# Reordering the end of the first block's neighbourhood attention, with the layer-norm statistics and leftover convolution taps, across TensorE, ScalarE and VectorE

A Trainium2 kernel in raw Bass, reviewed for correctness before it was run.

## The reference

~~~python
import jax, jax.numpy as jnp
from jax import lax
import numpy as np
D_MODEL = 1024
BATCH = 1
SEQ = 256
DEPTH = 1
GRID_W = 64
D_MIX = D_MODEL
D_CONV = D_MIX // 2
D_ATTN = D_MIX - D_CONV
HEAD_DIM = 64
N_HEADS = D_ATTN // HEAD_DIM
CONV_WIDTH = 31
NA_ROWS = 8
NA_COLS = 16
D_FF = -(-8 * D_MODEL // (3 * 256)) * 256
D_IN = 2 * D_CONV + 3 * D_ATTN
EPS = 1e-6
def rms_norm(x, g):
    xf = x.astype(jnp.float32)
    y = xf * lax.rsqrt(jnp.mean(xf * xf, axis=-1, keepdims=True) + EPS)
    return (y * g.astype(jnp.float32)).astype(x.dtype)
def layer_norm(x, g, b):
    xf = x.astype(jnp.float32)
    mu = jnp.mean(xf, axis=-1, keepdims=True)
    xc = xf - mu
    y = xc * lax.rsqrt(jnp.mean(xc * xc, axis=-1, keepdims=True) + EPS)
    return (y * g.astype(jnp.float32) + b.astype(jnp.float32)).astype(x.dtype)
def conformer_conv(a, gate, dw_kernel, dw_bias, ln_g, ln_b):
    u = a * jax.nn.sigmoid(gate)
    pad = CONV_WIDTH // 2
    y = lax.conv_general_dilated(
        u, dw_kernel[:, None, :], window_strides=(1,), padding=[(pad, pad)],
        dimension_numbers=("NWC", "WIO", "NWC"), feature_group_count=u.shape[-1])
    y = y + dw_bias
    y = layer_norm(y, ln_g, ln_b)
    return jax.nn.silu(y)
def neighbourhood_attention(q, k, v, rpb):
    B, S, H, Dh = q.shape
    rows = S // GRID_W
    kh = min(NA_ROWS, rows)
    kw = NA_COLS
    qg = q.reshape(B, rows, GRID_W, H, Dh)
    kg = k.reshape(B, rows, GRID_W, H, Dh)
    vg = v.reshape(B, rows, GRID_W, H, Dh)
    cols = jnp.arange(GRID_W)
    col_start = jnp.clip(cols - kw // 2, 0, GRID_W - kw)
    col_idx = col_start[:, None] + jnp.arange(kw)[None, :]
    col_bias_idx = col_idx - cols[:, None] + (NA_COLS - 1)
    scale = Dh ** -0.5
    def row_block(r):
        row_start = jnp.clip(r - kh // 2, 0, rows - kh)
        q_r = lax.dynamic_index_in_dim(qg, r, axis=1, keepdims=False)
        k_rows = lax.dynamic_slice_in_dim(kg, row_start, kh, axis=1)
        v_rows = lax.dynamic_slice_in_dim(vg, row_start, kh, axis=1)
        k_win = k_rows[:, :, col_idx]
        v_win = v_rows[:, :, col_idx]
        s = jnp.einsum("bqhd,brqchd->bhqrc", q_r, k_win,
                       preferred_element_type=jnp.float32) * scale
        row_bias_idx = row_start + jnp.arange(kh) - r + (NA_ROWS - 1)
        bias = rpb[:, row_bias_idx][:, :, col_bias_idx]
        s = s + jnp.transpose(bias, (0, 2, 1, 3))[None].astype(jnp.float32)
        p = jax.nn.softmax(s, axis=(-2, -1))
        return jnp.einsum("bhqrc,brqchd->bqhd", p.astype(v_win.dtype), v_win)
    out = lax.map(row_block, jnp.arange(rows))
    return jnp.moveaxis(out, 0, 1).reshape(B, S, H * Dh)
def first_inputs(seed: int = 0) -> dict:
    key = jax.random.key(seed)
    ks = jax.random.split(key, 16)
    f32 = jnp.float32
    n = lambda k, shape, s: (jax.random.normal(k, shape, f32) * s).astype(f32)
    return {
        "x": n(ks[0], (BATCH, SEQ, D_MODEL), 1.0),
        "norm1_g": 1.0 + n(ks[1], (DEPTH, D_MODEL), 0.02),
        "w_in": n(ks[2], (DEPTH, D_MODEL, D_IN), D_MODEL ** -0.5),
        "q_norm_g": 1.0 + n(ks[3], (DEPTH, HEAD_DIM), 0.02),
        "k_norm_g": 1.0 + n(ks[4], (DEPTH, HEAD_DIM), 0.02),
        "rpb": n(ks[5], (DEPTH, N_HEADS, 2 * NA_ROWS - 1, 2 * NA_COLS - 1), 0.1),
        "dw_kernel": n(ks[6], (DEPTH, CONV_WIDTH, D_CONV), CONV_WIDTH ** -0.5),
        "dw_bias": n(ks[7], (DEPTH, D_CONV), 0.02),
        "conv_ln_g": 1.0 + n(ks[8], (DEPTH, D_CONV), 0.02),
        "conv_ln_b": n(ks[9], (DEPTH, D_CONV), 0.02),
        "w_out": n(ks[10], (DEPTH, D_MIX, D_MODEL), D_MIX ** -0.5),
        "norm2_g": 1.0 + n(ks[11], (DEPTH, D_MODEL), 0.02),
        "w_gate": n(ks[12], (DEPTH, D_MODEL, D_FF), D_MODEL ** -0.5),
        "w_up": n(ks[13], (DEPTH, D_MODEL, D_FF), D_MODEL ** -0.5),
        "w_down": n(ks[14], (DEPTH, D_FF, D_MODEL), D_FF ** -0.5),
    }
def first_block(x, norm1_g, w_in, q_norm_g, k_norm_g, rpb, dw_kernel, dw_bias,
              conv_ln_g, conv_ln_b, w_out, norm2_g, w_gate, w_up, w_down):
    B, S, _ = x.shape
    splits = [D_CONV, 2 * D_CONV, 2 * D_CONV + D_ATTN, 2 * D_CONV + 2 * D_ATTN]
    for l in range(DEPTH):
        h = rms_norm(x, norm1_g[l])
        z = h @ w_in[l]
        a, gate, q, k, v = jnp.split(z, splits, axis=-1)
        conv_out = conformer_conv(a, gate, dw_kernel[l], dw_bias[l],
                                  conv_ln_g[l], conv_ln_b[l])
        q = rms_norm(q.reshape(B, S, N_HEADS, HEAD_DIM), q_norm_g[l])
        k = rms_norm(k.reshape(B, S, N_HEADS, HEAD_DIM), k_norm_g[l])
        v = v.reshape(B, S, N_HEADS, HEAD_DIM)
        attn_out = neighbourhood_attention(q, k, v, rpb[l])
        mix = jnp.concatenate([conv_out, attn_out], axis=-1)
        x = x + mix @ w_out[l]
        h = rms_norm(x, norm2_g[l])
        x = x + (jax.nn.silu(h @ w_gate[l]) * (h @ w_up[l])) @ w_down[l]
    return x
DEPTH_2 = 2
CHUNK = 64
ATTN_WIDTH = D_MODEL // 2
ATTN_HEADS = ATTN_WIDTH // HEAD_DIM
ROPE_DIM = HEAD_DIM // 4
ROPE_THETA = 500000.0
IDX_HEADS = 4
IDX_DIM = 64
IDX_SCALE = (IDX_DIM ** -0.5) * (IDX_HEADS ** -0.5)
TOPK_MAX = 256
QBLOCK = 64
CONV_WIDTH_2 = D_MODEL // 2
CONV_GROUPS = 8
CONV_K = 3
N_BRANCH = 2
MLP_HIDDEN = 4 * D_MODEL
PROJ_SIZES = (ATTN_WIDTH, ATTN_WIDTH, ATTN_WIDTH, IDX_HEADS * IDX_DIM, IDX_DIM, IDX_HEADS,
              CONV_WIDTH_2, CONV_WIDTH_2, CONV_WIDTH_2, N_BRANCH * D_MODEL)
IN_COLS = sum(PROJ_SIZES)
def rmsnorm(x, g):
    xf = x.astype(jnp.float32)
    y = xf * lax.rsqrt(jnp.mean(xf * xf, axis=-1, keepdims=True) + EPS)
    return (y * g.astype(jnp.float32)).astype(x.dtype)
def rope_tables(T):
    inv = 1.0 / (ROPE_THETA ** (jnp.arange(0, ROPE_DIM, 2, dtype=jnp.float32) / ROPE_DIM))
    ang = jnp.arange(T, dtype=jnp.float32)[:, None] * inv[None, :]
    return jnp.cos(ang), jnp.sin(ang)
def apply_partial_rope(x, cos, sin):
    half = ROPE_DIM // 2
    xr = x[..., :ROPE_DIM].astype(jnp.float32)
    x1, x2 = xr[..., :half], xr[..., half:]
    c = cos[None, :, None, :]
    s = sin[None, :, None, :]
    rot = jnp.concatenate([x1 * c - x2 * s, x2 * c + x1 * s], axis=-1)
    return jnp.concatenate([rot.astype(x.dtype), x[..., ROPE_DIM:]], axis=-1)
def dsa_attention(q, k, v, iq, ik, iw):
    B, T, H, Dh = q.shape
    topk = min(TOPK_MAX, T // 4)
    nblk = T // QBLOCK
    key_pos = jnp.arange(T)
    scale = Dh ** -0.5
    ikf = ik.astype(jnp.float32)
    def block(i):
        t0 = i * QBLOCK
        qb = lax.dynamic_slice_in_dim(q, t0, QBLOCK, axis=1)
        iqb = lax.dynamic_slice_in_dim(iq, t0, QBLOCK, axis=1).astype(jnp.float32)
        iwb = lax.dynamic_slice_in_dim(iw, t0, QBLOCK, axis=1).astype(jnp.float32)
        tpos = t0 + jnp.arange(QBLOCK)
        limit = (tpos // CHUNK + 1) * CHUNK
        admissible = key_pos[None, :] < limit[:, None]
        logits = jnp.einsum('bthd,bsd->bths', iqb, ikf)
        score = jnp.einsum('bths,bth->bts', jax.nn.relu(logits), iwb) * IDX_SCALE
        score = jnp.where(admissible[None], score, -jnp.inf)
        _, idx = lax.top_k(score, topk)
        valid = idx < limit[None, :, None]
        kg = jax.vmap(lambda kk, ii: kk[ii])(k, idx)
        vg = jax.vmap(lambda vv, ii: vv[ii])(v, idx)
        s = jnp.einsum('bthd,btkhd->bthk', qb, kg).astype(jnp.float32) * scale
        s = jnp.where(valid[:, :, None, :], s, -jnp.inf)
        p = jax.nn.softmax(s, axis=-1).astype(v.dtype)
        return jnp.einsum('bthk,btkhd->bthd', p, vg)
    out = lax.map(block, jnp.arange(nblk))
    return out.transpose(1, 0, 2, 3, 4).reshape(B, T, H * Dh)
def short_conv(xc, conv_w):
    T = xc.shape[1]
    xp = jnp.pad(xc, ((0, 0), (CONV_K - 1, 0), (0, 0)))
    out = xp[:, 0:T] * conv_w[0]
    for j in range(1, CONV_K):
        out = out + xp[:, j:j + T] * conv_w[j]
    return out
def second_inputs(seed: int = 0) -> dict:
    key = jax.random.key(seed)
    ks = jax.random.split(key, 12)
    f32 = jnp.float32
    x = jax.random.normal(ks[0], (BATCH, SEQ, D_MODEL), f32)
    norm_mix = 1.0 + 0.02 * jax.random.normal(ks[1], (DEPTH_2, D_MODEL), f32)
    w_in = jax.random.normal(ks[2], (DEPTH_2, D_MODEL, IN_COLS), f32) * D_MODEL ** -0.5
    conv_w = jax.random.normal(ks[3], (DEPTH_2, CONV_K, CONV_WIDTH_2), f32) * CONV_K ** -0.5
    w_attn_out = jax.random.normal(ks[4], (DEPTH_2, ATTN_WIDTH, D_MODEL), f32) * ATTN_WIDTH ** -0.5
    w_conv_out = jax.random.normal(ks[5], (DEPTH_2, CONV_WIDTH_2, D_MODEL), f32) * CONV_WIDTH_2 ** -0.5
    w_mix_out = jax.random.normal(ks[6], (DEPTH_2, D_MODEL, D_MODEL), f32) * D_MODEL ** -0.5
    norm_mlp = 1.0 + 0.02 * jax.random.normal(ks[7], (DEPTH_2, D_MODEL), f32)
    w_mlp_up = jax.random.normal(ks[8], (DEPTH_2, D_MODEL, MLP_HIDDEN), f32) * D_MODEL ** -0.5
    w_mlp_down = jax.random.normal(ks[9], (DEPTH_2, MLP_HIDDEN, D_MODEL), f32) * MLP_HIDDEN ** -0.5
    norm_final = 1.0 + 0.02 * jax.random.normal(ks[10], (D_MODEL,), f32)
    return {"x": x, "norm_mix": norm_mix, "w_in": w_in, "conv_w": conv_w,
            "w_attn_out": w_attn_out, "w_conv_out": w_conv_out, "w_mix_out": w_mix_out,
            "norm_mlp": norm_mlp, "w_mlp_up": w_mlp_up, "w_mlp_down": w_mlp_down,
            "norm_final": norm_final}
def second_block(x, norm_mix, w_in, conv_w, w_attn_out, w_conv_out, w_mix_out,
              norm_mlp, w_mlp_up, w_mlp_down, norm_final):
    B, T, D = x.shape
    cos, sin = rope_tables(T)
    offsets = np.cumsum(PROJ_SIZES)[:-1].tolist()
    for l in range(DEPTH_2):
        u = rmsnorm(x, norm_mix[l])
        proj = u @ w_in[l]
        q, k, v, iq, ik, iw, cB, cC, ch, g = jnp.split(proj, offsets, axis=-1)
        q = apply_partial_rope(q.reshape(B, T, ATTN_HEADS, HEAD_DIM), cos, sin)
        k = apply_partial_rope(k.reshape(B, T, ATTN_HEADS, HEAD_DIM), cos, sin)
        v = v.reshape(B, T, ATTN_HEADS, HEAD_DIM)
        iq = apply_partial_rope(iq.reshape(B, T, IDX_HEADS, IDX_DIM), cos, sin)
        ik = apply_partial_rope(ik[:, :, None, :], cos, sin)[:, :, 0, :]
        y_attn = dsa_attention(q, k, v, iq, ik, iw) @ w_attn_out[l]
        y_conv = (cB * short_conv(cC * ch, conv_w[l])) @ w_conv_out[l]
        gates = jax.nn.sigmoid(g.reshape(B, T, N_BRANCH, D))
        merged = gates[:, :, 0] * y_attn + gates[:, :, 1] * y_conv
        x = x + merged @ w_mix_out[l]
        u = rmsnorm(x, norm_mlp[l])
        x = x + jnp.square(jax.nn.relu(u @ w_mlp_up[l])) @ w_mlp_down[l]
    return rmsnorm(x, norm_final)
def setup_inputs(seed=0):
    out = dict(first_inputs(seed))
    for name, value in second_inputs(seed + 1).items():
        if name != "x":
            out[name + "_2"] = value
    return out
def reference(
    x, norm1_g, w_in, q_norm_g, k_norm_g, rpb, dw_kernel, dw_bias, conv_ln_g, conv_ln_b, w_out,
    norm2_g, w_gate, w_up, w_down, norm_mix_2, w_in_2, conv_w_2, w_attn_out_2, w_conv_out_2,
    w_mix_out_2, norm_mlp_2, w_mlp_up_2, w_mlp_down_2, norm_final_2,
):
    x = first_block(
        x, norm1_g, w_in, q_norm_g, k_norm_g, rpb, dw_kernel, dw_bias, conv_ln_g, conv_ln_b,
        w_out, norm2_g, w_gate, w_up, w_down,
    )
    return second_block(
        x, norm_mix_2, w_in_2, conv_w_2, w_attn_out_2, w_conv_out_2, w_mix_out_2, norm_mlp_2,
        w_mlp_up_2, w_mlp_down_2, norm_final_2,
    )
_drawn_inputs = setup_inputs
def setup_inputs(seed=0):
    import zlib
    import numpy as np
    out = dict(_drawn_inputs(seed))
    spreads = {}
    factors = {'q_norm_g': 5.871,
     'k_norm_g': 7.095,
     'conv_ln_g': 2.86,
     'conv_ln_b': 3.057,
     'norm_final_2': 23.686,
     'rpb': 7.03,
     'norm2_g': 4.217,
     'norm_mix_2': 3.178,
     'norm_mlp_2': 9.408}
    for name, (base, spread) in spreads.items():
        noise = np.random.default_rng([zlib.crc32(name.encode()), seed]).standard_normal(out[name].shape)
        drawn = base * np.exp(spread * noise) if base else spread * noise
        out[name] = __import__('jax').numpy.asarray(drawn.astype(out[name].dtype))
    for name, factor in factors.items():
        out[name] = (out[name] * factor).astype(out[name].dtype)
    return out
~~~

## The kernel before

This version passed the check below.

Parts that the change does not touch are left out, as marked.

~~~python
from contextlib import ExitStack, contextmanager
import numpy as np
import concourse.bass as bass
from concourse import mybir
F32 = mybir.dt.float32
F32R = mybir.dt.float32r
ALU = mybir.AluOpType
ACT = mybir.ActivationFunctionType
AX_X = mybir.AxisListType.X
P = 128
D = 1024
T = 256
NT = T // P
KD = D // P
HEADS, DH = 8, 64
DA = HEADS * DH
KA = DA // P
GRID_W, NA_ROWS, NA_COLS = 64, 8, 16
GRID_ROWS = T // GRID_W
TAPS = 31
RPB_COLS = 2 * NA_COLS - 1
HALF_W = GRID_W // NT
KEY_COLS = HALF_W + NA_COLS // 2
KEY_STEP = GRID_W - KEY_COLS
NKEYS = GRID_ROWS * KEY_COLS
BIAS_BACK = HALF_W - KEY_STEP
BIAS_RUN = (GRID_ROWS - 1) * RPB_COLS + KEY_COLS + BIAS_BACK
BIAS_ROW = BIAS_RUN + 1
SKEW_RUN = BIAS_RUN + (GRID_ROWS - 1) * RPB_COLS
PAD = TAPS // 2
D_FF = 2816
D_MLP = 4096
LAYERS = 2
IDX_HEADS = 4
CHUNK, TOPK = 64, 64
CONV_K = 3
ROPE_HALF = 8
EPS = 1e-6
SCALE = DH ** -0.5
IDX_SCALE = (64 ** -0.5) * (IDX_HEADS ** -0.5)
OUTSIDE = -1e30
NOT_ADMISSIBLE = -1e38
TAKEN = -3e38
COLS = 256
UNIT = 2048
RING, SPLIT = 6, 3
FF_BLOCKS, MLP_BLOCKS = D_FF // COLS, D_MLP // COLS
A_OUT, A_FF = 10, 14
A_UNITS = A_FF + 3 * FF_BLOCKS
L_CONV, L_ATTN, L_MIX, L_MLP = 22, 26, 30, 34
L_UNITS = L_MLP + 2 * MLP_BLOCKS
LOOPS = 5
IQ0, CB0, CC0, CH0, G0 = 1536, 1860, 2372, 2884, 3396
IDXW = CB0 - IQ0
L_TOKEN_COLS = [IQ0, 0, DA, 2 * DA]
L_COLS = [CC0, CC0 + 256, CH0, CH0 + 256, CB0, CB0 + 256] + [G0 + COLS * i for i in range(8)]
A_COLS = [512, 0, 768, 256]
A_TOKEN_COLS = [1024, 1536, 2048]
A_OUT_ROWS = [2, 3, 0, 1]
G_N1, G_N2, G_DWB, G_LNG, G_LNB, G_QG, G_KG, G_LAYER = 0, 8, 16, 20, 24, 28, 29, 30
LG_MIX, LG_MLP, LG_CONV, LG_N = 0, 8, 16, 28
G_N = G_LAYER + LAYERS * LG_N
L_FIRST = 8
A_TOKENS, A_FEATURES = 3, 4
L_TOKENS = L_FIRST // 2
L_FEAT = L_CONV - L_FIRST
POOL_LINKS = 23
SHIFTS = 4
SHIFT_CH = P // SHIFTS
TAP_SETS = (TAPS + SHIFTS - 1) // SHIFTS
SHIFTED = SHIFTS * (TAP_SETS - 1) + T
GROUPS = KA * SHIFTS
HALF_GROUPS = GROUPS // 2
DVE_SETS = 4
DVE_TAPS = 2 * DVE_SETS * SHIFTS
TAPS_AT = (0, 0, 5, 6, 4, 8, 0, 0, 0, 0)
WARM_START = 6
QUARTERS = ((0, 0), (1, 0), (0, 1), (1, 1))
FINAL = ((0, 0), (0, 1), (1, 0), (1, 1))
class Unit:
    def __init__(self, st, turns=0):
        self.st, self.turns = st, turns
        self.slot, self.buf = st % RING, st % SPLIT
        self.landed = 16 * (st // RING + 1) + 16 * turns
    def upto(self, back=0):
        return self.st - back + 1 + RING * self.turns
class Chain:
    def __init__(self, eng, sem):
        self.eng, self.sem, self.n, self.run = eng, sem, 0, 0
    def link(self, ins):
        self.n += 1
        ins.then_inc(self.sem, 1)
        self.eng.wait_ge(self.sem, self.n + self.run)
    def link_apart(self, ins, scratch):
        self.link(ins)
        self.eng.memset(scratch, 0.0)
    @contextmanager
    def loop(self, turns, per):
        with self.eng.Fori(0, turns) as i:
            n, run = self.n, self.run
            self.run = run + per * i
            yield i
            assert self.n - n == per, (self.n - n, per)
            self.n, self.run = n + per * turns, run
def build(nc, d):
    w_in = d["w_in"][0].rearrange("(k p) n -> p k n", p=P)
    w_out = d["w_out"][0].rearrange("(k p) n -> p k n", p=P)
    w_gate = d["w_gate"][0].rearrange("(k p) n -> p k n", p=P)
    w_up = d["w_up"][0].rearrange("(k p) n -> p k n", p=P)
    w_down = d["w_down"][0].rearrange("(k p) n -> p k n", p=P)
    def per_layer(name):
        return d[name].rearrange("l (k p) n -> p l k n", p=P)
    skewed = bass.AP(tensor=d["skew"].tensor, offset=0,
                     ap=[[HALF_W * SKEW_RUN, HEADS], [SKEW_RUN, HALF_W], [1, SKEW_RUN]])
    half_cu = T + 2 * PAD + 1
    rows_cu = 2 * half_cu
    scratch = [bass.AP(tensor=d["skew"].tensor, offset=at, ap=[[rows_cu, P], [half_cu, 2], [1, half_cu]])
               for at in (HEADS * HALF_W * SKEW_RUN, HEADS * HALF_W * SKEW_RUN + P * rows_cu)]
    w_in2, w_attn2, w_conv2 = per_layer("w_in_2"), per_layer("w_attn_out_2"), per_layer("w_conv_out_2")
    w_mix2, w_mup2, w_mdown2 = per_layer("w_mix_out_2"), per_layer("w_mlp_up_2"), per_layer("w_mlp_down_2")
    with ExitStack() as ctx:
        def sb(name, shape, dt=F32):
            return ctx.enter_context(nc.sbuf_tensor(name, shape, dt))
        def sem(name):
            return ctx.enter_context(nc.semaphore(name))
        raw = sb("raw", [P, RING, UNIT])
        whi = sb("whi", [P, SPLIT, UNIT], F32R)
        wlo = sb("wlo", [P, SPLIT, UNIT], F32R)
        x = sb("x", [P, NT, D])
        xn = sb("xn", [P, 4, 512])
        uhl = sb("uhl", [P, KD, 2 * T], F32R)
        mhi = sb("mhi", [P, KD, T], F32R)
        mlo = sb("mlo", [P, KD, T], F32R)
        big = sb("big", [P, 16, T])
        qtok = sb("qtok", [P, NT, DA])
        ktok = sb("ktok", [P, NT, DA])
        vtok = sb("vtok", [P, NT, DA])
# ... lines 138 to 198 left out
        acc = [ctx.enter_context(nc.psum_tensor(f"acc{i}", [P, 512], F32)) for i in range(4)]
        wide = [ctx.enter_context(nc.psum_tensor(f"wide{i}", [P, 2, 512], F32)) for i in range(2)]
        col = [wide[i // 2][:, i % 2, :] for i in range(4)]
        S_BANK, O_BANK = (acc[0], acc[1]), acc[3]
        MU, VAR, CONV_BANK = col[1], col[2], (acc[2], acc[3], col[2], col[0])
# ... lines 204 to 263 left out
        conv_ps = sem("conv_ps")
        conv_sb = sem("conv_sb")
        ln_mu = sem("ln_mu")
        ln_sum = sem("ln_sum")
# ... lines 268 to 468 left out
        def _(pe):
# ... lines 470 to 630 left out
            def grid_scores(p):
# ... lines 632 to 639 left out
                for t in range(NT):
                    for e in range(2):
# ... lines 642 to 645 left out
                        if t == NT - 1:
                            mm.then_inc(s_ps, 1)
            def turn_probs(a, h):
                pe.wait_ge(p_ok, HEADS * a + h + 1)
                if h >= 2:
# ... lines 651 to 656 left out
                tr.then_inc(p_ps, 1)
            def value_pair(a, p):
                pe.wait_ge(p_T, HEADS * a + 2 * p + 2)
                if p >= 1:
# ... lines 661 to 667 left out
                            probs = probs.rearrange("k (t r c) -> k r t c", t=NT, r=GRID_ROWS)
                        mm = pe.matmul(O_BANK[off:off + DH, t0:T], vtok[:, kt, h * DH:h * DH + DH],
                                       probs, start=kt == 0, stop=kt == NT - 1)
                        if kt == NT - 1:
                            mm.then_inc(o_ps, 1)
            pe.wait_ge(consts, 4)
            keep_warm(WARM_START)
            parameter_transposes()
            for f in range(KD):
                if f % 4 == 0:
                    pe.wait_ge(x_in[f // 4], 16)
                if f >= 6:
                    pe.wait_ge(u_lo, 2 * (f - 6) + 2)
                for t in range(NT):
                    tr = pe.transpose(first_bank(f)[:, t * P:t * P + P], x[:, t, f * P:f * P + P], ident[:])
                tr.then_inc(u_ps, 1)
            def convolve(c):
                first = DVE_SETS if c < 2 else 0
                for g in range(first, TAP_SETS):
                    for q in range(SHIFTS):
                        mm = pe.matmul(CONV_BANK[c][SHIFT_CH * q:SHIFT_CH * q + SHIFT_CH, 0:T], kst[2 * (c % 2) + q // 2][:, g, q % 2, :],
                                       shifted[:, SHIFTS * (c % 2) + q, SHIFTS * g:SHIFTS * g + T], start=g == first, stop=g == TAP_SETS - 1)
                mm.then_inc(conv_ps, 1)
            for j in range(A_OUT):
                u = a_unit(j)
                if 2 <= j <= 4:
                    pe.wait_ge(a_sum, j - 1)
                if j == 6:
                    pe.wait_ge(a_sum, 4)
                if j == 8:
                    pe.wait_ge(evac, 1)
                if j == 2:
                    pe.wait_ge(kx_sb, 2)
                if j == 3:
                    pe.wait_ge(rb_sb, 1)
                if j == 0:
                    first_features(u)
                elif j < 4:
                    wide_features(u, j % 2)
                else:
                    n = j // 2 % 2
                    token_half(u, j % 2, col[2 * n:2 * n + 2], between=(lambda: grid_scores(0)) if j == A_OUT - 1 else None)
                if j == 0:
                    tap_transposes()
                if j == 1:
                    spread_rn(acc[3], 1)
                if j == 7:
                    pe.wait_ge(kst_ok, 1)
                    pe.wait_ge(shift_in, 16 * 2 * SHIFTS)
                    convolve(0)
                    convolve(1)
                if j == 7 or j == 8:
                    n = j - 7
                    pe.wait_ge(qk_tok, n + 1)
                    if n:
                        pe.wait_ge(conv_sb, 2)
                    turn((qtok, ktok)[n], n, n == 0)
            def first_rows(t, between):
                r = A_OUT_ROWS[0]
                return rows_half(a_unit(A_OUT), t, mhi[:, 2 * r:2 * r + 2, :], mlo[:, 2 * r:2 * r + 2, :], True, False, between)
            for p in range(HEADS // 2):
                if p + 1 < HEADS // 2:
                    grid_scores(p + 1)
                if p == 0:
                    pe.wait_ge(edges_ok, NT)
                pe.wait_ge(evac, A_TOKENS - 1 if p == 0 else A_TOKENS)
                if p == 0:
                    pe.wait_ge(kst_ok, 2)
                    pe.wait_ge(shift_in, 2 * 16 * 2 * SHIFTS)
                if p < 2:
                    convolve(2 + p)
                elif p == 2:
                    pe.wait_ge(ln_sum, 1)
                    pe.matmul(MU[:, 0:T], ones[:], lnsq[:, 2, :], start=True, stop=True).then_inc(ln_mu, 1)
                if p >= 1:
                    value_pair(0, p - 1)
                if p < 3:
                    turn_probs(0, 2 * p)
                turn_probs(0, 2 * p + 1)
                if p == 2:
                    pe.wait_ge(w_lo, a_unit(A_OUT).upto())
                    pe.wait_ge(o_lo, 2)
                    pe.wait_ge(s_max, HEADS)
                    first_rows(0, lambda: turn_probs(0, HEADS - 2))
                    pe.wait_ge(ln_sum, 2)
                    pe.matmul(VAR[:, 0:T], ones[:], lne[:, 2, :], start=True, stop=True).then_inc(ln_var, 1)
            value_pair(0, HEADS // 2 - 1)
            first_rows(1, lambda: pe.wait_ge(o_lo, HEADS // 2)).then_inc(used, 1)
            u, r = a_unit(A_OUT + 1), A_OUT_ROWS[1]
            pe.wait_ge(w_lo, u.upto())
            rows(u, mhi[:, 2 * r:2 * r + 2, :], mlo[:, 2 * r:2 * r + 2, :], False, False)
            def conv_rows(i):
                pe.wait_ge(w_hi, a_unit(A_OUT + 2 + i).upto())
                pe.wait_ge(c_lo, i + 1)
            last_rows([(a_unit(A_OUT + 2), mhi[:, 0:2, :], mlo[:, 0:2, :]),
                       (a_unit(A_OUT + 3), mhi[:, 2:4, :], mlo[:, 2:4, :])], 1, conv_rows)
            wide_features_after(1, a_unit(A_FF), 0)
            wide_features(a_unit(A_FF + 1), 1)
            spread_rn(acc[3], 2)
            def ff_block(q, turns, start):
                gate, up, down = (a_unit(A_FF + 2 + 3 * q + r, turns) for r in range(3))
                pe.wait_ge(ff_a, 2 * turns + q + 1)
                wide_features(gate, 0)
                pe.wait_ge(ff_d, 2 * turns + q + 1)
                wide_features(up, 1)
                if start:
                    pe.wait_ge(rb_sb, 2)
                pe.wait_ge(w_lo, down.upto())
                pe.wait_ge(ff_lo, 2 * turns + q + 1)
                rows(down, mid(mhi, q), mid(mlo, q), start, False)
            for q in range(2):
                ff_block(q, 0, q == 0)
            with pe.Fori(1, LOOPS) as i:
                for q in range(2):
                    ff_block(q, i, False)
            pe.wait_ge(w_lo, a_unit(A_UNITS - 1).upto())
            pe.wait_ge(ff_lo, FF_BLOCKS)
            last_rows([(a_unit(A_UNITS - 1), mid(mhi, 0), mid(mlo, 0))], 2, layer=True)
            for l in range(LAYERS):
                k = 2 + 2 * l
                for j in range(L_CONV):
                    u = l_unit(l, j)
                    if j in (4, 6, 8, 9):
                        pe.wait_ge(evac, A_TOKENS + L_TOKENS * l + (4 if j == 9 else j // 2 - 1))
                    if j >= 10:
                        pe.wait_ge(fevac, A_FEATURES + L_FEAT * l + j - 9)
                    if j < 2:
                        token_half(u, j, col[2:4], IDXW, k, None if j else lambda: turn_quarter(k, 3, True))
                    elif j < L_FIRST:
                        n = (j // 2 + 1) % 2
                        token_half(u, j % 2, col[2 * n:2 * n + 2])
                    else:
                        wide_features(u, (j + 1) % 2)
                    if j == 2:
                        spread_rn(acc[3], 3 + l)
                    if j == 3:
                        pe.wait_ge(idx_tok, 2 * l + 2)
                        for c in range(2):
                            for t in range(NT):
                                pe.transpose(acc[0][:, c * T + t * P:c * T + t * P + P],
                                             iqtok[:, t, c * P:c * P + P], ident[:])
                        for t in range(NT):
                            tr = pe.transpose(acc[1][:, t * P:t * P + P], iktok[:, t, :], ident[:])
                        tr.then_inc(idx_ps, 1)
# ... lines 812 to 830 left out
                    if j >= 14 and j % 2 == 1:
# ... lines 832 to 834 left out
                        if p >= 1:
                            value_pair(1 + l, p - 1)
                        turn_probs(1 + l, 2 * p)
                        turn_probs(1 + l, 2 * p + 1)
                for i in range(4):
                    u = l_unit(l, L_CONV + i)
# ... lines 841 to 845 left out
                    if i == 0:
                        value_pair(1 + l, HEADS // 2 - 1)
                for i in range(4):
                    u = l_unit(l, L_ATTN + i)
# ... lines 850 to 881 left out
        def _(act):
# ... lines 883 to 913 left out
            def exps(a, h):
                act.wait_ge(s_max, HEADS * a + h + 1)
                for t in range(NT):
                    p = grid_probs(h, t) if first_block(a) else expo[h % 4][:, t, 0:keys(a, t)]
                    act.activation(p, p, ACT.Exp, bias=nmx[:, h % 4, t:t + 1], accum_out=den[:, h % 4, t:t + 1]).then_inc(s_exp, 1)
            def copy_probs(a, h):
                act.wait_ge(p_ps, HEADS * a + (h if first_block(a) else h // 2 * 2 + 1) + 1)
                if h >= 2:
# ... lines 922 to 924 left out
                else:
                    act.activation(prob[:, h % 2, 0:T], turned_probs(a, h, 0, 0, 2), ACT.Copy)
                    act.activation(prob[:, h % 2, T + P:2 * T], turned_probs(a, h, 1, 1, 2), ACT.Copy).then_inc(p_T, 1)
            def o_split(a, p):
                act.wait_ge(o_ps, HEADS * a + 2 * p + 2)
                act.activation(mhi[:, KA + p, :], O_BANK[:, 0:T], ACT.Copy).then_inc(o_hi, 1)
# ... lines 931 to 955 left out
                    .then_inc(a_low, 1)
            act.wait_ge(consts, 4)
            act.activation(sd[:, 2:3], eps[:, 0:1], ACT.Sqrt)
            parameters()
            for f in range(KD):
                act.wait_ge(u_ps, f + 1)
                act.activation(uhi[:, f, :], first_bank(f), ACT.Copy, scale=gcol[:, G_N1 + f:G_N1 + f + 1]).then_inc(u_hi, 2)
                if f % 4 == 3:
                    split_half(f // 4)
            split(a_unit(1))
            low_part(0)
            split(a_unit(2))
            squares(0)
            deviations(0)
            for j in range(A_OUT):
                u = a_unit(j)
                n = (j - 6) // 2
                if j == 6 or j == 8:
                    act.wait_ge(evac, j // 2 - 2)
                    act.activation(xn[:, 0:2, :], (qtok, ktok)[n][:], ACT.Square).then_inc(qsq, 1)
                if j == 1:
                    low_part(1)
                if j:
                    if j == 9:
                        copy_turned(0, 1, kT, gcol[:, G_KG:G_KG + 1])
                    split(a_unit(j + 2))
                if j in (2, 3):
                    low_part(j)
                if j == 6 or j == 8:
                    act.wait_ge(qss, n + 1)
                    act.activation(sd[:], ss[:], ACT.Sqrt, bias=eps[:, 0:1], scale=1.0 / DH).then_inc(qsd, 1)
                if j == 9:
                    exps(0, 0)
                if j == 8:
                    copy_turned(0, 0, qT, qg[:])
                if j == 0:
                    act.wait_ge(kx_ps, 1)
                    act.activation(kx[:], acc[2][:, 0:TAP_SETS * GROUPS], ACT.Copy).then_inc(kx_sb, 1)
                    act.activation(kcol, acc[2][:, P:P + DVE_SETS * SHIFTS * KA], ACT.Copy).then_inc(kx_sb, 1)
                elif j in (1, 3):
                    if j == 1:
                        spread_rn(acc[3], 1)
                    act.wait_ge(fevac, j)
                    act.activation(vtok[:, 0, :], vtok[:, 0, :], ACT.Sigmoid).then_inc(sig, 1)
                elif j in (5, 7, 9):
                    if j == 5:
                        act.wait_ge(diag_ok, 1)
                    if j == 9:
                        act.wait_ge(glu, 2)
                    evacuate_tokens(u, j // 2, (qtok, ktok, vtok)[j // 2 - 2])
            exps(0, 1)
            split(a_unit(A_OUT + 2))
            for p in range(HEADS // 2):
                h = 2 * p
                if h + 2 < HEADS:
                    exps(0, h + 2)
                if 1 <= p <= 2:
                    o_split(0, p - 1)
                copy_probs(0, h)
                if p == 3:
                    act.wait_ge(ln_var, 1)
                    act.activation(lnsd, VAR[:, 0:T], ACT.Sqrt, bias=eps[:, 0:1]).then_inc(ln_sd, 1)
                    o_split(0, 2)
                copy_probs(0, h + 1)
                if p < 3:
                    exps(0, h + 3)
                if p == 2:
                    for c in range(2):
                        f = slice(2 * c, 2 * c + 2)
                        act.wait_ge(ln_xc, c + 1)
                        act.activation(lnsq[:, f, :], y[:, f, :], ACT.Square).then_inc(ln_sq, 1)
                    act.activation(sd[:, 3:4], eps[:, 0:1], ACT.Sqrt)
            act.activation(sd[:, 6:7], eps[:, 0:1], ACT.Sigmoid)
            o_split(0, 3)
            for c in range(KA):
                act.wait_ge(ln_y, c + 1)
                act.activation(lne[:, c, :], y[:, c, :], ACT.Sigmoid, bias=gcol[:, G_LNB + c:G_LNB + c + 1]).then_inc(ln_e, 1)
            for p in range(2):
                act.wait_ge(c_ok, 2 * p + 2)
                act.activation(mhi[:, 2 * p:2 * p + 2, :], y[:, 2 * p:2 * p + 2, :], ACT.Copy).then_inc(c_hi, 1)
            split(a_unit(A_OUT + 3))
            for j in range(A_OUT + 2, A_FF - 1):
                split(a_unit(j + 2))
            raw_hi(1, gcol, G_N2)
            split(a_unit(A_FF + 1))
            split(a_unit(A_FF + 2))
            squares(1)
            deviations(1)
            def gate_low(q, gate):
                act.wait_ge(used, gate.upto())
                act.activation(ff_e[q].rearrange("p (c t) -> p c t", c=2), wide[0][:, :, T:2 * T], ACT.Copy).then_inc(ff_b, 1)
            def gate_sigmoid(q, count):
                act.wait_ge(ff_g, count)
                act.activation(ff_h[q], ff_e[q], ACT.Sigmoid).then_inc(ff_act, 1)
            def up_low(q, up):
                act.wait_ge(used, up.upto())
                act.activation(ff_e[1 - q].rearrange("p (c t) -> p c t", c=2), wide[1][:, :, T:2 * T], ACT.Copy).then_inc(ff_c, 1)
            def ff_split(h, s, count):
                act.wait_ge(ff_ok, count)
                act.activation(mid(mhi, s), h.rearrange("p (c t) -> p c t", c=2), ACT.Copy).then_inc(ff_hi, 1)
            def ff_block(q, turns):
                j, b = A_FF + 2 + 3 * q, (1 + q) % 2
                gate_low(b, a_unit(j, turns))
                gate_sigmoid(b, 2 * turns + q + 2)
                split(a_unit(j + 3, turns))
                up_low(b, a_unit(j + 1, turns))
                ff_split(ff_h[b], b, 2 * turns + q + 2)
            def ff_weights(q, turns):
                split(a_unit(A_FF + 3 + 3 * q, turns))
                split(a_unit(A_FF + 4 + 3 * q, turns))
            gate_low(0, a_unit(A_FF))
            split(a_unit(A_FF + 3))
            up_low(0, a_unit(A_FF + 1))
            spread_rn(acc[3], 2)
            gate_sigmoid(0, 1)
            split(a_unit(A_FF + 4))
            ff_split(ff_h[0], 0, 1)
            ff_block(0, 0)
            ff_weights(1, 0)
            ff_block(1, 0)
            with act.Fori(1, LOOPS) as i:
                for q in range(2):
                    ff_weights(q, i)
                    ff_block(q, i)
            for l in range(LAYERS):
# ... lines 1081 to 1088 left out
                for j in range(L_CONV):
# ... lines 1090 to 1109 left out
                    if j in (18, 20):
                        o_split(1 + l, (j - 18) // 2)
                    if j == 1:
                        act.wait_ge(used, u.upto())
# ... lines 1114 to 1128 left out
                    if j >= 14 and j % 2 == 1:
                        copy_probs(1 + l, j - 15)
                        copy_probs(1 + l, j - 14)
                for j in range(L_CONV, L_MLP):
                    if j == L_CONV:
                        o_split(1 + l, 2)
                    if j < L_MLP - 1:
                        split(l_unit(l, j + 2), unit_size(True, j + 2))
                    if j == L_CONV:
                        o_split(1 + l, 3)
                        act.wait_ge(fevac, A_FEATURES + L_FEAT * l + L_FEAT)
                    if j < L_MIX:
# ... lines 1141 to 1197 left out
        def _(dve):
# ... lines 1199 to 1261 left out
            def softmax_norm(a, h):
# ... lines 1263 to 1270 left out
                ins.then_inc(p_ok, 1)
            def o_split(a, p):
                dve.wait_ge(o_hi, HEADS // 2 * a + p + 1)
                dve.tensor_tensor(mlo[:, KA + p, :], O_BANK[:, 0:T], mhi[:, KA + p, :].bitcast(F32), ALU.subtract)\
# ... lines 1275 to 1280 left out
            def conv_taps():
                n = 0
                for w in range(DVE_SETS * SHIFTS):
                    for c in range(2):
# ... lines 1285 to 1295 left out
                        yield c
            taps = conv_taps()
            def halves_sum(j):
                v = vtok[:, j % 2, :].rearrange("p (c t) -> p c t", c=2)
# ... lines 1300 to 1332 left out
            def conv_evac(c):
                dve.wait_ge(conv_ps, c + 1)
                if c < 2:
                    dve.wait_ge(conv_dve, sum(TAPS_AT[0:8]))
                    dve.tensor_tensor(y[:, c, :], CONV_BANK[c][:, 0:T], y[:, c, :], ALU.add).then_inc(conv_sb, 1)
                    return
                dve.tensor_scalar(y[:, c, :], CONV_BANK[c][:, 0:T], gcol[:, G_DWB + c:G_DWB + c + 1], None, ALU.add)\
                    .then_inc(conv_sb, 1)
            def channel_sum(src, dst):
                link(dve.tensor_tensor(dst[:, 0:2, :], src[:, 0:2, :], src[:, 2:4, :], ALU.add))
                dve.tensor_tensor(dst[:, 2, :], dst[:, 0, :], dst[:, 1, :], ALU.add).then_inc(ln_sum, 1)
            def norm_probs(h):
                dve.wait_ge(s_exp, NT * (h + 1))
                link(dve.reciprocal(rden[:, h % 4, :], den[:, h % 4, :]))
                for t in range(NT):
                    ins = dve.tensor_scalar(grid_probs(h, t), grid_probs(h, t), rden[:, h % 4, t:t + 1], None, ALU.mult)
                ins.then_inc(p_ok, 1)
            dve.memset(zeros[:], 0.0).then_inc(consts, 1)
            dve.memset(eps[:], EPS).then_inc(consts, 1)
            dve.memset(ones[:], 1.0 / DA).then_inc(consts, 1)
            link(dve.memset(cu[:], 0.0))
            dve.wait_ge(par_sb, 2)
            for f in range(KD):
                dve.wait_ge(u_hi, 2 * f + 2)
                dve.scalar_tensor_tensor(ulo[:, f, :], first_bank(f), gcol[:, G_N1 + f:G_N1 + f + 1], uhi[:, f, :].bitcast(F32),
                                         ALU.mult, ALU.subtract).then_inc(u_lo, 2)
                if f % 4 == 3:
                    split_half(f // 4)
            split(a_unit(1))
            halves_sum(0)
            split(a_unit(2))
            inverse(1)
            for j in range(A_OUT):
                if j == 1:
                    halves_sum(1)
                if j == 2:
                    gated(0)
                    halves_sum(2)
                if j in (1, 2, 3, 4, 5, 7):
                    split(a_unit(j + 2))
                if j == 4:
                    gated(1)
                if j == 3:
                    halves_sum(3)
                if j == 1:
                    dve.wait_ge(rb_sb, 1)
                if j in (1, 3):
                    scale_gate_a(j // 2)
                if j in (6, 8):
                    n = (j - 6) // 2
                    tok = (qtok, ktok)[n][:].rearrange("p t (h d) -> p (t h) d", d=DH)
                    dve.wait_ge(qsq, n + 1)
                    dve.tensor_reduce(ss[:], xn[:, 0:2, :].rearrange("p t (h d) -> p (t h) d", d=DH), AX_X, ALU.add)\
                        .then_inc(qss, 1)
                    dve.wait_ge(qsd, n + 1)
                    link(dve.reciprocal(rq, sd[:]))
                    dve.tensor_tensor(tok, tok, rq.unsqueeze(2).broadcast_to([P, NT * HEADS, DH]), ALU.mult)\
                        .then_inc(qk_tok, 1)
                    if j == 6:
                        split(a_unit(j + 2))
                if j == 1:
                    tap_stationaries(0)
                if j == 2:
                    dve.wait_ge(kx_sb, 2)
                for _ in range(TAPS_AT[j]):
                    next(taps)
                if j == 7:
                    conv_evac(0)
                    conv_evac(1)
                if j == 8:
                    tap_stationaries(1)
            dve.wait_ge(bias_in, 16 * GRID_ROWS)
            softmax_max(0, 0)
            softmax_max(0, 1)
            split(a_unit(A_OUT))
            for p in range(HEADS // 2):
                for e in range(2):
                    h = 2 * p + e
                    norm_probs(h)
                    if h + 2 < HEADS:
                        softmax_max(0, h + 2)
                if p == 0:
                    split(a_unit(A_OUT + 1))
                if p == 3:
                    dve.wait_ge(ln_sq, 2)
                    channel_sum(lnsq, lne)
                    split(a_unit(A_OUT + 2))
                if p == 1:
                    dve.wait_ge(conv_sb, 2)
                    for _ in taps:
                        pass
                if p == 1:
                    o_split(0, 0)
                if p < 2:
                    conv_evac(2 + p)
                if p == 1:
                    dve.wait_ge(conv_dve, DVE_TAPS)
                    dve.wait_ge(conv_sb, KA)
                    channel_sum(y, lnsq)
                for c in range(2 if p == 2 else 0):
                    f = slice(2 * c, 2 * c + 2)
                    if c == 0:
                        dve.wait_ge(ln_mu, 1)
                    dve.tensor_tensor(y[:, f, :], y[:, f, :], MU[:, 0:T].unsqueeze(1).broadcast_to([P, 2, T]), ALU.subtract)\
                        .then_inc(ln_xc, 1)
                if p == 2:
                    o_split(0, 1)
            dve.wait_ge(ln_sd, 1)
            link(dve.reciprocal(lnr[:, 0:P], lnsd[:, 0:P]))
            o_split(0, 2)
            link(dve.reciprocal(lnr[:, P:T], lnsd[:, P:T]))
            for c in range(KA):
                if c == 2:
                    o_split(0, 3)
                dve.scalar_tensor_tensor(y[:, c, :], y[:, c, :], gcol[:, G_LNG + c:G_LNG + c + 1], lnr, ALU.mult, ALU.mult)\
                    .then_inc(ln_y, 1)
            for c in range(KA):
                dve.wait_ge(ln_e, c + 1)
                dve.scalar_tensor_tensor(y[:, c, :], y[:, c, :], gcol[:, G_LNB + c:G_LNB + c + 1], lne[:, c, :], ALU.add, ALU.mult)\
                    .then_inc(c_ok, 1)
            for p in range(2):
                f = slice(2 * p, 2 * p + 2)
                dve.wait_ge(c_hi, p + 1)
                dve.tensor_tensor(mlo[:, f, :], y[:, f, :], mhi[:, f, :].bitcast(F32), ALU.subtract).then_inc(c_lo, 1)
            for j in range(A_OUT + 1, A_FF - 1):
                split(a_unit(j + 2))
            raw_norm(1, gcol, G_N2, a_unit(A_FF - 1), False)
            split(a_unit(A_FF + 1))
            split(a_unit(A_FF + 2))
            inverse(2)
            def gate_sum(q, count):
                e = ff_e[q].rearrange("p (c t) -> p c t", c=2)
                dve.wait_ge(ff_b, count)
                dve.tensor_tensor(e, wide[0][:, :, 0:T], e, ALU.add).then_inc(ff_a, 1)
            def gate_scale(q, count):
                e = ff_e[q].rearrange("p (c t) -> p c t", c=2)
                dve.wait_ge(ff_a, count)
                dve.tensor_tensor(e, e, rnb[:].unsqueeze(1).broadcast_to([P, 2, T]), ALU.mult).then_inc(ff_g, 1)
            def up_sum(q, count):
                v = ff_e[1 - q].rearrange("p (c t) -> p c t", c=2)
                dve.wait_ge(ff_c, count)
                dve.tensor_tensor(v, wide[1][:, :, 0:T], v, ALU.add).then_inc(ff_d, 1)
                dve.wait_ge(ff_d, count)
            def swish(q, count):
                dve.wait_ge(ff_act, count)
                return dve.tensor_tensor(ff_h[q], ff_h[q], ff_e[q], ALU.mult)
            def gated_up(q):
                dve.tensor_tensor(ff_h[q], ff_h[q], ff_e[1 - q], ALU.mult).then_inc(ff_ok, 1)
            def ff_split(h, s, count):
                dve.wait_ge(ff_hi, count)
                dve.tensor_tensor(mid(mlo, s), h.rearrange("p (c t) -> p c t", c=2), mid(mhi, s).bitcast(F32),
                                  ALU.subtract).then_inc(ff_lo, 1)
            def ff_block(q, turns):
                j, b, count = A_FF + 2 + 3 * q, (1 + q) % 2, 2 * turns + q + 2
                gate_sum(b, count)
                gate_scale(b, count)
                split(a_unit(j + 3, turns))
                swish(b, count)
                up_sum(b, count)
                gated_up(b)
                ff_split(ff_h[b], b, count)
            def ff_weights(q, turns):
                split(a_unit(A_FF + 3 + 3 * q, turns))
                split(a_unit(A_FF + 4 + 3 * q, turns))
            gate_sum(0, 1)
            split(a_unit(A_FF + 3))
            up_sum(0, 1)
            dve.wait_ge(rb_sb, 2)
            gate_scale(0, 1)
            link(swish(0, 1))
# ... lines 1503 to 1518 left out
            for l in range(LAYERS):
# ... lines 1520 to 1528 left out
                split(l_unit(l, 0), unit_size(True, 0))
                raw_norm(2 + 2 * l, lg, LG_MIX, l_unit(l, -1), True, lambda: split(l_unit(l, 1), unit_size(True, 1)), True)
                split(l_unit(l, 2))
                inverse(3 + l)
                dve.tensor_scalar(rni[:], rn[:, 0:NT], IDX_SCALE, None, ALU.mult).then_inc(rn_ok, 1)
                for j in range(L_CONV):
# ... lines 1535 to 1570 left out
                    if j in (18, 20):
                        o_split(1 + l, (j - 18) // 2)
                    if j == 19:
                        dve.wait_ge(c_hi, 3 + l)
                        dve.tensor_tensor(mlo[:, 0:KA, :], y[:], mhi[:, 0:KA, :].bitcast(F32), ALU.subtract).then_inc(c_lo, 1)
                for j in range(L_CONV, L_MLP):
                    if j == L_CONV:
                        o_split(1 + l, 2)
                        feature_evac(L_CONV - 1)
                    if j < L_MLP - 1:
                        split(l_unit(l, j + 2), unit_size(True, j + 2))
                    if j == L_CONV:
                        o_split(1 + l, 3)
                    if L_ATTN < j <= L_MIX:
                        i = j - L_ATTN - 1
# ... lines 1586 to 1698 left out
_MATRICES = ["x", "w_in", "rpb", "w_out", "w_gate", "w_up", "w_down", "w_in_2", "w_attn_out_2", "w_conv_out_2",
# ... lines 1700 to 1704 left out
def parameter_rows(inputs):
    def rows(a):
        return np.asarray(a).reshape(-1, P)
    qk = [np.tile(np.asarray(inputs[name])[0], P // DH)[None] for name in ("q_norm_g", "k_norm_g")]
# ... lines 1709 to 1711 left out
def kernel(**inputs):
# ... lines 1713 to 1716 left out
    for name in _MATRICES:
        a = np.ascontiguousarray(inputs[name])
        arrays[f"in_{name}"] = a
        d[name] = nc.dram_tensor(f"in_{name}", a.shape, F32, kind="ExternalInput").ap()
    arrays["in_rope"] = rope_table()
    d["rope"] = nc.dram_tensor("in_rope", arrays["in_rope"].shape, F32, kind="ExternalInput").ap()
    arrays["in_params"] = parameter_rows(inputs)
    d["params"] = nc.dram_tensor("in_params", arrays["in_params"].shape, F32, kind="ExternalInput").ap()
    d["out"] = nc.dram_tensor("out", (1, T, D), F32, kind="ExternalOutput").ap()
    d["skew"] = nc.dram_tensor("skew", (HEADS, 2 * GRID_ROWS - 1, GRID_W, GRID_W), F32).ap()
# ... lines 1727 to 1729 left out
~~~

## The change

The change shortens the tail of the first block's attention. TensorE computes the value product of the second-last head pair inside the first half of the output projection, so its pair loop needs only three trips. ScalarE and VectorE split that pair before they turn to the layer norm's variance, and ScalarE takes the square root after the last probability copy. VectorE also runs six of the nine leftover depthwise taps earlier, in projection step 8, so that less convolution work sits between the softmax steps.

~~~diff
--- before.py
+++ after.py
@@ -73,8 +73,9 @@
 HALF_GROUPS = GROUPS // 2
 DVE_SETS = 4
 DVE_TAPS = 2 * DVE_SETS * SHIFTS
 TAPS_AT = (0, 0, 5, 6, 4, 8, 0, 0, 0, 0)
+LATE_TAPS = 6
 WARM_START = 6
 QUARTERS = ((0, 0), (1, 0), (0, 1), (1, 1))
 FINAL = ((0, 0), (0, 1), (1, 0), (1, 1))
 class Unit:
@@ -724,9 +725,12 @@
                     turn((qtok, ktok)[n], n, n == 0)
             def first_rows(t, between):
                 r = A_OUT_ROWS[0]
                 return rows_half(a_unit(A_OUT), t, mhi[:, 2 * r:2 * r + 2, :], mlo[:, 2 * r:2 * r + 2, :], True, False, between)
-            for p in range(HEADS // 2):
+            def last_pair_turn():
+                turn_probs(0, HEADS - 2)
+                value_pair(0, HEADS // 2 - 2)
+            for p in range(HEADS // 2 - 1):
                 if p + 1 < HEADS // 2:
                     grid_scores(p + 1)
                 if p == 0:
                     pe.wait_ge(edges_ok, NT)
@@ -740,16 +744,15 @@
                     pe.wait_ge(ln_sum, 1)
                     pe.matmul(MU[:, 0:T], ones[:], lnsq[:, 2, :], start=True, stop=True).then_inc(ln_mu, 1)
                 if p >= 1:
                     value_pair(0, p - 1)
-                if p < 3:
-                    turn_probs(0, 2 * p)
+                turn_probs(0, 2 * p)
                 turn_probs(0, 2 * p + 1)
                 if p == 2:
                     pe.wait_ge(w_lo, a_unit(A_OUT).upto())
                     pe.wait_ge(o_lo, 2)
                     pe.wait_ge(s_max, HEADS)
-                    first_rows(0, lambda: turn_probs(0, HEADS - 2))
+                    first_rows(0, last_pair_turn)
                     pe.wait_ge(ln_sum, 2)
                     pe.matmul(VAR[:, 0:T], ones[:], lne[:, 2, :], start=True, stop=True).then_inc(ln_var, 1)
             value_pair(0, HEADS // 2 - 1)
             first_rows(1, lambda: pe.wait_ge(o_lo, HEADS // 2)).then_inc(used, 1)
@@ -1012,12 +1015,13 @@
                 if 1 <= p <= 2:
                     o_split(0, p - 1)
                 copy_probs(0, h)
                 if p == 3:
+                    o_split(0, 2)
+                copy_probs(0, h + 1)
+                if p == 3:
                     act.wait_ge(ln_var, 1)
                     act.activation(lnsd, VAR[:, 0:T], ACT.Sqrt, bias=eps[:, 0:1]).then_inc(ln_sd, 1)
-                    o_split(0, 2)
-                copy_probs(0, h + 1)
                 if p < 3:
                     exps(0, h + 3)
                 if p == 2:
                     for c in range(2):
@@ -1400,8 +1404,11 @@
                     conv_evac(0)
                     conv_evac(1)
                 if j == 8:
                     tap_stationaries(1)
+                    dve.wait_ge(conv_sb, 2)
+                    for _ in range(LATE_TAPS):
+                        next(taps)
             dve.wait_ge(bias_in, 16 * GRID_ROWS)
             softmax_max(0, 0)
             softmax_max(0, 1)
             split(a_unit(A_OUT))
@@ -1417,30 +1424,28 @@
                     dve.wait_ge(ln_sq, 2)
                     channel_sum(lnsq, lne)
                     split(a_unit(A_OUT + 2))
                 if p == 1:
-                    dve.wait_ge(conv_sb, 2)
                     for _ in taps:
                         pass
-                if p == 1:
-                    o_split(0, 0)
                 if p < 2:
                     conv_evac(2 + p)
                 if p == 1:
                     dve.wait_ge(conv_dve, DVE_TAPS)
                     dve.wait_ge(conv_sb, KA)
                     channel_sum(y, lnsq)
+                    o_split(0, 0)
                 for c in range(2 if p == 2 else 0):
                     f = slice(2 * c, 2 * c + 2)
                     if c == 0:
                         dve.wait_ge(ln_mu, 1)
                     dve.tensor_tensor(y[:, f, :], y[:, f, :], MU[:, 0:T].unsqueeze(1).broadcast_to([P, 2, T]), ALU.subtract)\
                         .then_inc(ln_xc, 1)
                 if p == 2:
                     o_split(0, 1)
+            o_split(0, 2)
             dve.wait_ge(ln_sd, 1)
             link(dve.reciprocal(lnr[:, 0:P], lnsd[:, 0:P]))
-            o_split(0, 2)
             link(dve.reciprocal(lnr[:, P:T], lnsd[:, P:T]))
             for c in range(KA):
                 if c == 2:
                     o_split(0, 3)
~~~

## The check

The check is the build for the chip, then a run in the instruction-level simulator with its race detector on. The run must end, and the outputs must be finite and agree with the reference within bounds. The ways it can end:

A. it passes
B. a data race: two accesses to the same memory (SBUF, PSUM or DRAM) that nothing orders, a PSUM bank conflict among them
C. a semaphore race: a wait that different increments can meet, or an increment or clear that is not ordered with a wait and can change what the wait sees
D. deadlock or hang: instructions wait on each other for ever, whether the build finds the cycle, the simulator stops, or the run times out
E. NaN or inf turns up in an output or on the way
F. wrong values: finite, but they differ from the reference by more than the check allows
G. a read of memory that was never written or still holds another tile's data, or an access out of bounds
H. the build refuses the kernel: no space, an operand or instruction that the hardware rules do not allow, or a check of the builder such as low-precision accumulation
I. the chip stops the program with an error

## The review, before the run

**Probability transposes, `p_ps` and `p_T` (highest risk).** In the first block each head needs one `turn_probs(0, h)`, which ends in `tr.then_inc(p_ps, 1)`. ScalarE's `copy_probs(0, h)` waits `p_ps >= h + 1` and then raises `p_T`. `value_pair(0, p)` waits `p_T >= 2 * p + 2`.

TensorE's turns before the change:
- Trips p = 0, 1, 2 turned heads 0 to 5.
- The `between` callback of `first_rows(0, ...)` turned head 6.
- Trip p = 3 skipped `turn_probs(0, 2 * p)` but still ran `turn_probs(0, 2 * p + 1)`, which is head 7.

That makes eight increments, which agrees with the later layers' bases of `HEADS * a`.

TensorE's turns after the change:
- `for p in range(HEADS // 2 - 1)` gives p = 0, 1, 2, so heads 0 to 5.
- `last_pair_turn` runs `turn_probs(0, HEADS - 2)`, head 6, and then `value_pair(0, HEADS // 2 - 2)`, pair 2.
- The VAR matmul follows, and then directly `value_pair(0, HEADS // 2 - 1)`.

The removed fourth trip held two things. Pair 2's value product was moved, but the turn of head 7 appears nowhere. `p_ps` therefore stops at 7.

The state this leads to:
- ScalarE at p = 3 runs `copy_probs(0, 6)` (`p_ps` 7, met) and `o_split(0, 2)` (`o_ps` 6, met). Then `copy_probs(0, 7)` waits for `p_ps >= 8`.
- TensorE issues the VAR matmul and enters `value_pair(0, 3)`, which waits for `p_T >= 8`. Only seven copies have run.
- VectorE finishes `norm_probs(7)` and `o_split(0, 2)`, then stops at `dve.wait_ge(ln_sd, 1)`. That increment now lies behind ScalarE's blocked copy.

The next `turn_probs` calls belong to the later layers and come after TensorE's blocked wait in program order. Nothing can supply the eighth increment.

**VAR bank (second doubt).** `VAR` is `col[2]`, the first bank of `wide[1]`.
- Before, ScalarE read it ahead of `copy_probs(0, 7)`, so `p_T >= 8` in `value_pair(0, 3)` put that read before `first_rows(1, ...)`.
- Now the read follows the copy, and VectorE's `o_split(0, 2)` no longer follows `ln_sd`.
- The remaining link is `o_lo >= 4`, waited for inside `first_rows(1)`'s callback. If that half writes `wide[1]` before the callback, the bank is unguarded. `rows_half` is not shown.
- Execution blocks before this point, so it cannot be the first failure.

**Late taps.**
- `DVE_TAPS` is 32 and `TAPS_AT` sums to 23. Six late taps leave three for `for _ in taps`.
- `conv_evac` for channels 0 and 1 still waits for 23, and the sum at p = 1 still waits for 32.
- `dve.wait_ge(conv_sb, 2)` moved along with the taps, so updates of `y` still follow the evacuation. Safe.

**VectorE `o_split(0, 0)` after `channel_sum`.** `conv_evac(3)` needs `conv_ps` 4, and TensorE issues `convolve(3)` before `value_pair(0, 0)`. TensorE then needs `ln_sum` 1 for MU before pair 1. No cycle.

**`value_pair(0, 2)` inside `first_rows(0)`.** It needs `p_T` 6, and of TensorE's work `copy_probs(0, 5)` depends only on what is already issued. TensorE has also waited for `o_lo >= 2`, so `O_BANK`, which is `acc[3]`, has been split for pair 1. Safe.

**MU bank.** VectorE's two `ln_xc` subtractions precede `o_split(0, 1)`, and TensorE waits for `o_lo >= 2` before the first output rows. Unchanged and safe.

**Shapes, dtypes and numerics.** No operand, shape or function changes. Adding the taps earlier keeps their order in the sum. No new uninitialised read is visible.

The place that deserves the least trust is the shortened pair loop, where head 7 has a copy and a value product but no transpose.

Chances: A 2%, B 4%, C 1%, D 91%, E 0.5%, F 0.5%, G 0.5%, H 0.4%, I 0.1%.

Forecast: D

## The result

The version deadlocked.

~~~text
DeadlockException: Deadlock detected!
simulate(): machine quiescent with 21 timeline(s) still parked — deadlock:
  core 0 I-1117: parked on SemWait { wait: SyncWait { sync_type: semaphore, id: 155, ant_name: Some("p_T"), wait_mode: sem_ge_imm, wait_value: Some(8), wait_reg: None }, receive_overhead_ns: 12 }
  core 0 I-5639: parked on SemWait { wait: SyncWait { sync_type: semaphore, id: 154, ant_name: Some("p_ps"), wait_mode: sem_ge_imm, wait_value: Some(8), wait_reg: None }, receive_overhead_ns: 4 }
  core 0 I-7092: parked on SemWait { wait: SyncWait { sync_type: semaphore, id: 173, ant_name: Some("ln_sd"), wait_mode: sem_ge_imm, wait_value: Some(1), wait_reg: None }, receive_overhead_ns: 7 }
  core 0 I-7094: parked on DeviceAcquire { device: Engine { engine: DVE, component: WAIT_STAGE }, role: OTHER, parts: DeviceParts { mask: 65535, mode: 0 } }
  core 0 I-7096: parked on DeviceAcquire { device: Engine { engine: DVE, component: WAIT_STAGE }, role: OTHER, parts: DeviceParts { mask: 65535, mode: 0 } }
  core 0 I-7097: parked on DeviceAcquire { device: Engine { engine: DVE, component: WAIT_STAGE }, role: OTHER, parts: DeviceParts { mask: 65535, mode: 0 } }
  core 0 I-7099: parked on DeviceAcquire { device: Engine { engine: DVE, component: WAIT_STAGE }, role: OTHER, parts: DeviceParts { mask: 65535, mode: 0 } }
  core 0 I-7100: parked on DeviceAcquire { device: Engine { engine: DVE, component: WAIT_STAGE }, role: OTHER, parts: DeviceParts { mask: 65535, mode: 0 } }
  core 0 I-7101: parked on DeviceAcquire { device: Engine { engine: DVE, component: WAIT_STAGE }, role: OTHER, parts: DeviceParts { mask: 65535, mode: 0 } }
  core 0 I-7103: parked on DeviceAcquire { device: Engine { engine: DVE, component: WAIT_STAGE }, role: OTHER, parts: DeviceParts { mask: 65535, mode: 0 } }
  core 0 I-7105: parked on DeviceAcquire { device: Engine { engine: DVE, component: WAIT_STAGE }, role: OTHER, parts: DeviceParts { mask: 65535, mode: 0 } }
  core 0 I-7113: parked on DeviceAcquire { device: Engine { engine: DVE, component: ISSUE_QUEUE }, role: OTHER, parts: DeviceParts { mask: 65535, mode: 0 } }
  core 0 I-8701: parked on SemWait { wait: SyncWait { sync_type: semaphore, id: 135, ant_name: Some("evac"), wait_mode: sem_ge_reg, wait_value: None, wait_reg: Some("Pool_tmp_8698") }, receive_overhead_ns: 35 }
  core 0 I-8702: parked on DeviceAcquire { device: Engine { engine: Pool, component: WAIT_STAGE }, role: OTHER, parts: DeviceParts { mask: 65535, mode: 0 } }
  core 0 I-8703: parked on DeviceAcquire { d
~~~

## The repair

A later version passed the same check. Against the failing version:

~~~diff
--- before.py
+++ after.py
@@ -746,18 +746,19 @@
                 if p >= 1:
                     value_pair(0, p - 1)
                 turn_probs(0, 2 * p)
                 turn_probs(0, 2 * p + 1)
                 if p == 2:
                     pe.wait_ge(w_lo, a_unit(A_OUT).upto())
                     pe.wait_ge(o_lo, 2)
                     pe.wait_ge(s_max, HEADS)
                     first_rows(0, last_pair_turn)
+                    turn_probs(0, HEADS - 1)
                     pe.wait_ge(ln_sum, 2)
                     pe.matmul(VAR[:, 0:T], ones[:], lne[:, 2, :], start=True, stop=True).then_inc(ln_var, 1)
             value_pair(0, HEADS // 2 - 1)
             first_rows(1, lambda: pe.wait_ge(o_lo, HEADS // 2)).then_inc(used, 1)
             u, r = a_unit(A_OUT + 1), A_OUT_ROWS[1]
             pe.wait_ge(w_lo, u.upto())
             rows(u, mhi[:, 2 * r:2 * r + 2, :], mlo[:, 2 * r:2 * r + 2, :], False, False)
             def conv_rows(i):
                 pe.wait_ge(w_hi, a_unit(A_OUT + 2 + i).upto())
~~~

## Why

**The fault.** Head 7 of the first block lost its transpose when the pair loop lost its last trip. In the before version, trip p = 3 of `for p in range(HEADS // 2):` issued two pieces of work on TensorE, besides an `evac` wait that trip 1 had already made. It ran `value_pair(0, p - 1)`, which is pair 2, and `turn_probs(0, 2 * p + 1)`, which is head 7. It issued no grid scores, no convolution and no even-head turn, because of the conditions around them.

The change shortens the loop to `range(HEADS // 2 - 1)`. It moves pair 2 into `last_pair_turn`, but no line takes over head 7.

**The count.** `turn_probs` ends in `tr.then_inc(p_ps, 1)`.

| | Trips p = 0, 1, 2 | Callback of `first_rows(0, ...)` | Trip p = 3 | Total |
|---|---|---|---|---|
| Before | heads 0 to 5 | head 6 | head 7 | 8 |
| After | heads 0 to 5 | head 6 | none | 7 |

**Waiters and holders, in code order.**

- **TensorE.** It runs trips 0 to 2, `first_rows(0, last_pair_turn)` and the VAR matmul. It then reaches `value_pair(0, HEADS // 2 - 1)`, whose first line `pe.wait_ge(p_T, HEADS * a + 2 * p + 2)` asks for 8 at a = 0, p = 3. This matches the parked wait on `p_T` with value 8.
- **ScalarE.** In trip p = 3 it runs `copy_probs(0, 6)` and `o_split(0, 2)`, then `copy_probs(0, 7)`. That call waits for `p_ps` at 7 + 1 = 8, the parked wait on `p_ps`. The eighth `p_T` increment belongs to this same call, whose first-block lines are left out of the print. The `Sqrt` that raises `ln_sd` comes after it.
- **VectorE.** It leaves its pair loop, passes `o_split(0, 2)` and stops at `dve.wait_ge(ln_sd, 1)`, the parked wait on `ln_sd`.

So VectorE waits for ScalarE, ScalarE waits for an eighth turn from TensorE, and TensorE waits for ScalarE's eighth copy. The only other printed calls that raise `p_ps` are those of the later layers. They lie behind TensorE's blocked wait.

The entries parked on `WAIT_STAGE` and `ISSUE_QUEUE` of DVE fit instructions queued behind the blocked VectorE wait. The Pool entry waits on `evac` with a register value that the message does not give.

**The repair.** One line does it: `turn_probs(0, HEADS - 1)`, placed after `first_rows(0, last_pair_turn)` and before `pe.wait_ge(ln_sum, 2)`. It restores the eighth `p_ps`. `copy_probs(0, 7)` can then run and raise `p_T` to 8, and ScalarE can go on to `ln_sd`.

The position introduces no new cycle. Head 7's turn needs `p_ok` at 8, which VectorE raises in `norm_probs(7)`. That call comes ahead of the second `channel_sum`, which TensorE waits for next.

This is a cure, because the missing work is put back. Lowering the waits would have left head 7's probabilities untransposed and the later `HEADS * a` bases off by one (not run).

The diff touches nothing else. The late taps, the new ScalarE order and the moved VectorE splits are all in the passing version, so none of them caused the hang.

**Not settled.** The tool text is cut off, so not all of the 21 parked entries can be read. The parked entries for the waits on `p_T`, `p_ps` and `ln_sd` do not name their engine. The assignment above comes from the semaphore names and values matched to the printed lines. What the `evac` wait needed cannot be counted from the printed code.

## On a chip

It would hang on a chip too: no instruction that can still run would raise `p_ps` to 8, so three engines wait for ever. This rests on the counts in the code and on the Trainium skill's page "Debugging Trainium Hangs", which names an unsatisfiable set of semaphore waits as a cause of kernel hangs that end in an execution timeout.

## The review in hindsight

The review named the cause and chose the right letter. The deciding step was listing what the removed fourth trip had held: "Pair 2's value product was moved, but the turn of head 7 appears nowhere." It then followed the count of 7 to all three blocked waits, and the message shows all three: `p_T` at 8, `p_ps` at 8 and `ln_sd` at 1. The message also shows a wait on `evac`, which the review did not mention. It also checked that the later layers' turns could not supply the eighth increment.

Its second doubt, that `VAR` might be left unguarded, stayed open because `rows_half` is not printed. The repaired version keeps the same ScalarE order and the same VectorE split order, and it passed with the race detector on. The detector raised no objection to that reordering. The review was right to say that it could not be the first failure.

## What to carry to other kernels

When a loop loses a trip because its work was moved elsewhere, list every call that trip still made, with its conditions evaluated, and find the new home of each one. Then count the increments of each semaphore those calls raise against every wait on it, leaving out increments that can come only after that wait. Here 7 turns met a wait for 8. A call under a condition such as `if p < 3` is easy to match with its replacement, while the unconditional call beside it can be lost.
